# A change to a kernel

A Trainium2 kernel in raw Bass. Each change is traced through the code before it is run; then its result is given, and at the end why.

## The inputs

From the reference program:

~~~python
D_MODEL = 1024
BATCH = 1
SEQ = 512
DEPTH = 2
GRID_W = 64
ROPE_THETA = 500000.0
Q_BLOCK = 128
A_HEADS = 4
A_HEAD_DIM = 64
A_ROT = A_HEAD_DIM // 4
A_Q = A_HEADS * 2 * A_HEAD_DIM
A_K = A_HEADS * 2 * A_HEAD_DIM
A_V = A_HEADS * 2 * A_HEAD_DIM
B_HEADS = 8
B_NOPE = 64
B_ROPE = 32
B_V = 64
B_Q_RANK = 256
B_KV_RANK = 128
C_HEADS = 16
C_HEAD_DIM = 64
C_WIDTH = C_HEADS * C_HEAD_DIM
NA_ROWS = 8
NA_COLS = 16
N_GROUPS = 4
EXPERTS_PER_GROUP = 8
N_EXPERTS = N_GROUPS * EXPERTS_PER_GROUP
TOP_K = 2
D_EXPERT = 512
MOE_BLOCK = 128
DN_ALPHA = (2 * DEPTH) ** 0.25
DN_BETA = (8 * DEPTH) ** -0.25
LN_EPS = 1e-5
RMS_EPS = 1e-6
EVEN_IN = A_Q + A_K + A_V + B_Q_RANK + B_KV_RANK + B_ROPE
EVEN_SPLITS = (A_Q, A_Q + A_K, A_Q + A_K + A_V, A_Q + A_K + A_V + B_Q_RANK,
               A_Q + A_K + A_V + B_Q_RANK + B_KV_RANK)
EVEN_OUT = A_HEADS * 2 * A_HEAD_DIM + B_HEADS * B_V
N_EVEN = (DEPTH + 1) // 2
N_ODD = DEPTH // 2
RET_HEADS = 4
RET_DK = 128
RET_DV = 128
def setup_inputs(seed=0):
    out = dict(first_inputs(seed))
    for name, value in second_inputs(seed + 1).items():
        if name != "x":
            out[name + "_2"] = value
    return out
def setup_inputs(seed=0):
    import zlib
    import numpy as np
    out = dict(_drawn_inputs(seed))
    spreads = {}
    factors = {'even_lam_k2': 3.022,
     'even_subln_g': 4.19,
     'even_q_norm_g': 8.0,
     'even_kv_norm_g': 6.708,
     'odd_rel_bias': 8.0,
     'b_router_group': 7.7,
     'b_router_expert': 4.487,
     'norm_ffn_2': 3.04,
     'gdn_out_gain_2': 6.839,
     'lru_b_a_2': 200.0,
     'lru_b_x_2': 64.0,
     'ffn_conv_b_2': 5.498,
     'norm_final_2': 25.707,
     'lru_conv_b_2': 8.0,
     'lru_w_a_2': 3.055}
    for name, (base, spread) in spreads.items():
        noise = np.random.default_rng([zlib.crc32(name.encode()), seed]).standard_normal(out[name].shape)
        drawn = base * np.exp(spread * noise) if base else spread * noise
        out[name] = __import__('jax').numpy.asarray(drawn.astype(out[name].dtype))
    for name, factor in factors.items():
        out[name] = (out[name] * factor).astype(out[name].dtype)
    return out
~~~

## The kernel

This version passes the check below. Parts that the changes do not touch are left out, as marked.

~~~python
from contextlib import ExitStack
import itertools
import math
import concourse.bass as bass
from concourse import mybir
ALU = mybir.AluOpType
ACT = mybir.ActivationFunctionType
F32 = mybir.dt.float32
F32R = mybir.dt.float32r
U32 = mybir.dt.uint32
I32 = mybir.dt.int32
AX_X = mybir.AxisListType.X
P = 128
D = 1024
S = 512
T = S // P
KD = D // P
BANK = 512
# ... lines 19 to 30 left out
SPAN, HANKEL = 32, 39
# ... lines 32 to 34 left out
EXPERTS = GROUPS * PER_GROUP
ROUTES = GROUPS + EXPERTS
TOP_K = 2
CAP = 96
NARROW = 64
# ... lines 40 to 47 left out
BIG = 16896
# ... lines 49 to 57 left out
def shape_constants():
    import numpy as np
    cols, at, n = [], {}, 0
# ... lines 61 to 63 left out
        full = np.zeros((P, a.shape[1]), np.float32)
        full[:a.shape[0]] = a
        cols.append(full)
        at[name] = (n, a.shape[1])
# ... lines 68 to 76 left out
    put("places", np.tile(np.arange(CAP), (P, 1)))
# ... lines 78 to 111 left out
        self.sem, self.seen = sem, {}
    def next(self, eng, k=1):
        self.seen[id(eng)] = self.seen.get(id(eng), 0) + k
        return self.seen[id(eng)]
class Use:
    def __init__(self, bank, n):
        self.bank, self.n = bank, n
class Plan:
    def __init__(self):
        self.uses = [0] * N_BANKS
        self.at = 0
# ... lines 123 to 126 left out
    def take(self, n=1):
        out = []
        for _ in range(n):
            out.append(Use(self.at, self.uses[self.at]))
            self.uses[self.at] += 1
            self.at = (self.at + 1) % N_BANKS
        return out
    def pick(self, bank):
        self.uses[bank] += 1
        return Use(bank, self.uses[bank] - 1)
# ... lines 137 to 147 left out
def build(nc, a, out, stages=99):
    table, where = shape_constants()
    ctx = ExitStack()
    with ctx:
# ... lines 152 to 162 left out
        big = sb_and_rounded("big", [P, BIG])
        X = sb("X", [P, T, D])
        XH = sb_and_rounded("XH", [P, T, D])
# ... lines 166 to 175 left out
        def k(name):
            o, w = where[name]
            return const[:, o:o + w]
        ident = k("ident")
# ... lines 180 to 182 left out
        full = [sem(f"bank{i}_full") for i in range(N_BANKS)]
        drained = [sem(f"bank{i}_drained") for i in range(N_BANKS)]
# ... lines 185 to 188 left out
        dve_done = Signal(sem("dve_done"))
# ... lines 190 to 192 left out
        def signal(name):
            if name not in sig:
                sig[name] = Signal(sem(name))
            return sig[name]
# ... lines 197 to 202 left out
        def ps(u):
            return psum[u.bank]
        plan = Plan()
        U, W = {}, {}
# ... lines 207 to 253 left out
        def plan_windows(first):
# ... lines 255 to 259 left out
            for i in range(groups * T + 3):
# ... lines 261 to 266 left out
                if i >= 3 and i % T == 3 and len(U["o1_T"]) < groups:
                    U["o1_T"].append(plan.pick(banks + len(U["o1_T"]) % 2))
        def plan_moe(l):
            U[f"route{l}"] = [plan.pick(b) for b in ((6, 7, 2, 3), (2, 3, 4, 5))[l]]
            plan.at = (plan.at + T) % N_BANKS
            base = list(plan.uses)
            U[f"moe{l}"] = base
            plan.freed[4] = plan.freed[5] = ("bank", U[f"route{l}"][0])
            plan.freed[1], plan.freed[3] = plan.freed[0], plan.freed[2]
            per_layer = (EXPERTS + 1,) * 2 + (EXPERTS,) * 2 + (EXPERTS - 1,) * 2
            W[f"moe{l}"] = ([l * n for n in per_layer], list(plan.freed))
# ... lines 278 to 283 stand in the diff
        def plan_ffn(l):
            plan_linear(f"ffn{l}_up", KF * FF_COLS, per_chunk=4, dmas=2)
            n = len(DOWN_ROWS)
            W[f"ffn{l}_down"] = [plan.chunk(nk, D, D) for _, nk in DOWN_ROWS]
            U[f"ffn{l}_down"] = plan.take(N_BANKS)
# ... lines 289 to 294 left out
        for i in EVEN_ORDER:
# ... lines 296 to 303 left out
            if i == 1:
                U["ukv"] = plan.take(2 * T)
# ... lines 306 to 308 left out
        plan.freed[0] = ("bank", U["uq"][-1])
        plan.slot = 0
        plan_pairs(plan.at)
        plan_linear("even_o", D)
# ... lines 313 to 318 stand in the diff
            W["qkv"].append(plan.chunk(KD, BANK, BANK))
            U["qkv"].append([])
            for t in range(T):
                if i == 4 and len(U["rel_bias"]) < 2 * T:
                    U["rel_bias"] += plan.take(2)
                U["qkv"][i] += plan.take()
            plan.freed[W["qkv"][i].slot] = ("bank", U["qkv"][i][-1])
        plan_windows(U["qkv"][5][T - 1].bank + 1)
        plan.slot = 2
        plan.freed[0] = ("scores", U["C"]["s"][-1][1])
# ... lines 329 to 334 stand in the diff
        gdn = U["gdn"]
        def dense(p, *tiles):
            for q in tiles:
                if q == 0:
                    W["mix_in"].append(plan.chunk(KD, BANK, BANK))
                    U["mix_in"].append([])
                U["mix_in"][p] += plan.take()
                if q == T - 1:
                    plan.freed[W["mix_in"][p].slot] = ("bank", U["mix_in"][p][q])
# ... lines 344 to 445 left out
        plan.freed[2] = ("bank", gdn[T - 1]["o"])
        W["mix_out"].append(plan.chunk(KD, BANK, BANK))
        U["mix_out"].append([plan.pick(b) for b in (4, 6, 7, 5)])
        plan.freed[0], plan.freed[2] = (("bank", us[-1]) for us in U["mix_out"])
        plan.at = 0
# ... lines 451 to 467 left out
        def carve(spec, base=0):
# ... lines 469 to 523 left out
        M = carve([("XE", (2, D)), ("XET", (2, KD, P)), ("hid", (2, D_EXPERT)), ("YE", (2, D))], 8192)
        M["XN"] = M["XET"]
        M["XET"] = M["XET"][:, :, :, 0:CAP]
        M["XET_lo"] = XH[:, 0:2, :].rearrange("p b (k c) -> p b k c", k=KD)[:, :, :, 0:CAP]
        M["HT_lo"] = XH[:, 2:4, 0:KE * P].rearrange("p b (k c) -> p b k c", k=KE)[:, :, :, 0:CAP]
# ... lines 529 to 534 stand in the diff
        M["YG"] = big[:, 8192:8192 + T * D].rearrange("p (t d) -> p t d", t=T)
        R = carve([("A", (T, TOP_K, EXPERTS)), ("tmp", (T, TOP_K, EXPERTS)), ("M", (T, EXPERTS)), ("L", (T, EXPERTS)),
                   ("LP", (T, 8)), ("g8", (T, 8)), ("e8", (T, 8)), ("v8", (T, 8)), ("sel", (T, 8, GROUPS)), ("Mc", (T + 1, EXPERTS)),
                   ("n", (EXPERTS,)), ("row", (EXPERTS,))], 15616)
        N_ = carve([("GR", (T, 512)), ("GD", (T, 512)), ("QKVT", (12, S)), ("VR", (T, 512)), ("RQK", (T, 1024))])
        N_["rt"] = lnp[:, :, :].rearrange("p a b -> p (a b)").rearrange("p (a h d) -> p a h d", a=4, d=HEAD // 2)
        N_["QKT"] = big[:, 0:2048].rearrange("p (b a s) -> p b a s", b=2, a=2)
        N_["sc"] = big[:, 2048:3328]
# ... lines 543 to 552 left out
        G = {"gm": by_head(lnp[:, 0, 0:512]), "dec": by_head(lnp[:, 0, 512:1024]), "eg": by_head(lnp[:, 1, 0:512]),
# ... lines 554 to 578 left out
        x_lo_T = big[:, 3 * T * D:4 * T * D].rearrange("p (k s) -> p k s", k=KD)
# ... lines 580 to 588 left out
        for name, rows in (("ln1_g", 16), ("ln1_b", 16), ("ln2_g", 16), ("ln2_b", 16), ("norm_mix_2", 16), ("norm_ffn_2", 16),
                           ("lru_conv_b_2", 8), ("lru_b_a_2", 8), ("lru_b_x_2", 8), ("lru_lambda_2", 8),
                           ("lru_conv_w_2", 32), ("gdn_conv_w_2", 48), ("ffn_conv_w_2", 6 * KF * 2), ("ffn_conv_b_2", 2 * KF * 2)):
# ... lines 592 to 623 left out
        grp, gw, gsum, ediff = stat(T), stat(T), stat(T), stat(T)
        gdiff, ohg = stat(T, GROUPS), stat(T, GROUPS)
        ek, pos2, over, keep, slotf, wts, wtmp = (stat(T, TOP_K) for _ in range(7))
# ... lines 627 to 701 left out
        def _(sp):
# ... lines 703 to 721 left out
            def load_experts(l):
                n0, freed = W[f"moe{l}"]
                base = U[f"moe{l}"]
# ... lines 725 to 730 left out
                def next_gate_up(e):
                    w = expert_at(e + 1)
                    for (b, js), n in zip(((2, GATE), (3, UP)), halves_used(l, e)):
                        sp.wait_ge(signal("half_used").sem, n)
                        expert_half(w, js[0])
                        sp.wait_ge(full[b], e + (base[b] + 1))
                        expert_half(w, js[1])
                def next_down(e):
# ... lines 739 to 741 left out
                    sp.wait_ge(full[6], e + base[6])
# ... lines 743 to 757 left out
                for j in DOWN:
                    if j == DOWN[0]:
                        sp.wait_ge(signal("half_used").sem, halves_used(l, EXPERTS - 1)[0])
                    else:
                        sp.wait_ge(full[2], base[2] + EXPERTS)
                    sp.dma_start(last_down(expert_raw, j), w[j % 2]).then_inc(half_loaded[j - 4], 16)
                with sp.If(overflow(sp) > 0):
                    for b in (2, 3, 6):
                        sp.wait_ge(full[b], base[b] + EXPERTS)
# ... lines 767 to 787 left out
            sp.dma_start(X[:, :, :], a["x"][0].rearrange("(t p) d -> p t d", p=P)).then_inc(signal("x_loaded").sem, 16)
# ... lines 789 to 793 left out
            if on(5):
# ... lines 795 to 797 left out
                for i, told in ((0, "v2_low"), (1, "v2_high")):
# ... lines 799 to 804 left out
                    for half in range(2):
                        rows = slice(64 - 64 * half, P - 64 * half)
                        sp.dma_start(C["V2"][i][64 * half:64 * half + 64, :, :], C["H"][rows, half:half + 3, cols]).then_inc(signal(told).sem, 16)
# ... lines 808 to 825 left out
        def _(pool):
# ... lines 827 to 856 left out
            def rows_through(l):
                base = U[f"moe{l}"]
# ... lines 859 to 863 left out
                def scatter(e):
                    for b in (5, 6):
                        pool.wait_ge(drained[b], base[b] + e + 1)
                    pool.indirect_dma_start(
                        expert_rows, bass.IndirectOffsetOnAxis(ap=used[0:slots_of(e), e:e + 1], axis=0), M["YE"][0:slots_of(e), e % 2, :], None,
                        bounds_check=EXPERTS * CAP - 1, oob_is_err=False,
                    ).then_inc(signal(f"y_stored{e % 2}").sem, 16)
                pool.wait_ge(signal("used_ready").sem, l + 1)
                pool.wait_ge(signal("rows_sent").sem, 16 * T * TOP_K * (l + 1))
                gather(1)
                for e in range(EXPERTS):
                    if e >= 2:
                        scatter(e - 2)
                    if e + 2 < EXPERTS:
# ... lines 878 to 889 stand in the diff
                        ).then_inc(signal(f"rows_back{t}").sem, 16)
            pool.memset(ones[:, :], 1.0).then_inc(signal("ones_ready").sem, 1)
# ... lines 892 to 915 left out
            if on(4):
                pool.wait_ge(signal("rows_zeroed").sem, signal("rows_zeroed").next(pool, 16))
                pool.wait_ge(signal("x_normed").sem, signal("x_normed").next(pool, T))
# ... lines 919 to 930 left out
            if on(6):
                pool.wait_ge(signal("x_normed").sem, signal("x_normed").next(pool, 2 * T))
# ... lines 933 to 963 left out
            if on(9):
                pool.wait_ge(signal("xh_ready").sem, 2 * T)
# ... lines 966 to 971 left out
            if on(11):
                pool.wait_ge(signal("xh_ready").sem, 4 * T)
# ... lines 974 to 976 left out
        def _(act):
# ... lines 978 to 1012 left out
            def tiles_T(name):
                for i, u in enumerate(U[name]):
                    t, b = divmod(i, 2)
                    act.wait_ge(full[u.bank], u.n + 1)
# ... lines 1017 to 1024 stand in the diff
                act.wait_ge(act_done.sem, act_done.next(act))
                act.activation(XH[:, t, :], X[:, t, :], ACT.Square, bias=neg_mean[:, t:t + 1], accum_out=ssq[:, 20 + t:21 + t]).then_inc(
                    signal("x_moments").sem, 1)
                act.wait_ge(signal("x_moments").sem, signal("x_moments").next(act))
# ... lines 1029 to 1062 left out
                        act.wait_ge(drained[u.bank], u.n + 1)
            def negated(j, bias):
                return act.activation(C["raw"][:, :, j // 2, :, j % 2 * 4:j % 2 * 4 + 4], bias.rearrange("p (j h r) -> p h r j", j=4, h=C_HEADS), ACT.Copy, scale=-1.0)
            def early_bias():
                for half in range(2):
                    act.wait_ge(signal(f"y_stored{half}").sem, 16 * (EXPERTS // 2))
                for j in range(EARLY_BIAS):
                    u = U["rel_bias"][j]
                    act.wait_ge(full[u.bank], u.n + 1)
                    act.activation(C["early_bias"][j], ps(u)[:, :], ACT.Copy).then_inc(drained[u.bank], 1)
            def qk_bands(g):
# ... lines 1074 to 1205 left out
            def experts(l):
                base, us = U[f"moe{l}"], U[f"route{l}"]
                n0, freed = W[f"moe{l}"]
                def wait_use(sems, b, e):
                    act.wait_ge(sems[b], e + (base[b] + 1))
# ... lines 1211 to 1231 left out
                def round_last(j):
                    act.wait_ge(half_loaded[j - 4], 16 * (n0[j - 4] + EXPERTS + 1))
                    act.activation(one_pass(last_down(expert_hi, j)), last_down(expert_raw, j), ACT.Copy).then_inc(
# ... lines 1235 to 1241 stand in the diff
                def stage_0():
                    silu(0, 0)
# ... lines 1244 to 1297 left out
                stage(2 * h + 3, 1, h + 1, last=True)
                out_rows(EXPERTS - 1, 1, EXPERTS // 2 - 1, True)
                with act.If(overflow(act) > 0):
                    with act.Fori(0, EXPERTS) as i:
                        for t in range(T):
# ... lines 1303 to 1308 stand in the diff
                act.activation(y_sq, X[:, t, :], ACT.Square, accum_out=ssq[:, t:t + 1]).then_inc(signal("x_ssq").sem, 1)
                act.wait_ge(signal("x_ssq").sem, signal("x_ssq").next(act))
# ... lines 1311 to 1341 left out
            for name in chan_at:
# ... lines 1343 to 1345 left out
                done = 0
# ... lines 1347 to 1416 left out
                round_chunk(W["even_o"][1])
            if on(3):
# ... lines 1419 to 1433 stand in the diff
                windows()
                round_chunk(W["odd_o"][1])
# ... lines 1436 to 1452 stand in the diff
                        u = U["mix_in"][p][t]
                        act.wait_ge(full[u.bank], u.n + 1)
                        act.activation(dst[:, t, :], ps(u)[:, :], how).then_inc(drained[u.bank], 1)
                        act.wait_ge(drained[u.bank], u.n + 1)
                def conv_silu(p, m):
                    u = U["mix_in"][p][m]
# ... lines 1459 to 1637 left out
            if on(9):
# ... lines 1639 to 1685 left out
                early, last = range(0, KD // 2), range(KD // 2, KD)
# ... lines 1687 to 1720 left out
        def _(pe):
# ... lines 1722 to 1937 left out
            def turn_tile(name, src, t, told):
                pe.wait_ge(signal(told).sem, signal(told).next(pe))
                for b in range(2):
# ... lines 1941 to 1943 left out
                    for j in range(4):
                        kk = 4 * b + j
                        ins = pe.transpose(ps(u)[:, j * P:(j + 1) * P], src[:, t, kk * P:(kk + 1) * P], ident)
# ... lines 1947 to 1950 left out
            def keep_warm(v, n):
                if v.n:
                    pe.wait_ge(drained[v.bank], v.n)
                for _ in range(n):
# ... lines 1955 to 1960 stand in the diff
                    pe.wait_ge(drained[u.bank], u.n)
                pe.wait_ge(signal("shift_ready").sem, signal("shift_ready").next(pe))
                for i in range(4):
                    for half in range(2):
                        at = shift(j)[:, 3 - i, 4 - 4 * half:12 - 4 * half, :].rearrange("p r c -> p (r c)")
                        ins = pe.matmul(ps(u)[:, P * i:P * i + P], at, rel_sb[:, P * half:P * half + P], start=(half == 0), stop=(half == 1))
# ... lines 1967 to 2024 left out
            def first_chunk_by_tile(name, turned, src, told, lo_at, fillers):
                keep_warm(U[turned][0], fillers)
                turn_tile(turned, src, 0, told)
                for t in range(T):
                    turned_tile(turned, t)
                    linear_chunk(W[name][0], U[name][0], lo_at=lo_at, tiles=(t,),
                                 between=(lambda: turn_tile(turned, src, t + 1, told)) if t + 1 < T else None)
# ... lines 2032 to 2048 left out
                ins = pe.matmul(ps(u)[:, 0:2 * EXPERTS], k("before"), R["M"][:, 2 * q:2 * q + 2, :].rearrange("p t e -> p (t e)"), start=False, stop=True)
                ins.then_inc(full[u.bank], 1)
            def first_rows(l, q):
                base = U[f"moe{l}"]
                pe.wait_ge(signal("first_marked").sem, signal("first_marked").next(pe))
                for b in range(2):
                    if q == 0:
                        pe.wait_ge(drained[b], base[b])
# ... lines 2057 to 2067 left out
                turn_tile(normed, X, 0, "x_normed")
                linear_chunk(c, us, tiles=(T - 1,), lo_at=lo_at, hi_at=hi_at)
                turn_tile(normed, X, 1, "x_normed")
                logits(l, 0)
                turn_tile(normed, X, 2, "x_normed")
                logits(l, 1)
                turn_tile(normed, X, 3, "x_normed")
# ... lines 2075 to 2083 left out
            def experts(l):
                base = U[f"moe{l}"]
                us = U[f"route{l}"]
                def wait_use(sems, b, e, more=0):
                    pe.wait_ge(sems[b], e + (base[b] + more))
# ... lines 2089 to 2204 left out
                with pe.If(overflow(pe) > 0):
                    for b in range(7):
                        pe.wait_ge(drained[b], base[b] + EXPERTS)
# ... lines 2208 to 2235 left out
            def first_T_by_halves(c, us, tiles, name):
                for half in range(2):
# ... lines 2238 to 2241 left out
                    at, ts = slice(2 * half * P, 2 * (half + 1) * P), slice(2 * half, 2 * half + 2)
# ... lines 2243 to 2250 left out
                            turn_tile(name, XH, T - 1, "xh_ready")
# ... lines 2252 to 2276 left out
                                turn_tile(into, XH, t - 1, "xh_ready")
# ... lines 2278 to 2310 left out
            for q, u in enumerate(U["ukv"]):
# ... lines 2312 to 2314 left out
                pe.matmul(ps(u)[:, :], E["latT"][2][:, t * P:(t + 1) * P], E["ukv_w"][:, h * BANK:(h + 1) * BANK], start=True, stop=True).then_inc(full[u.bank], 1)
# ... lines 2316 to 2320 left out
                mixer_out("even_o", "o0_T", 0, hi_at=lambda t, kk: XT[:, kk, t * P:(t + 1) * P] if kk < KD // 2 else pair_hi(kk - KD // 2)[:, t * P:(t + 1) * P])
            if on(4):
# ... lines 2323 to 2331 stand in the diff
                    for j in range(EARLY_BIAS + 2 * t, min(EARLY_BIAS + 2 * t + 2, 2 * T)):
                        rel_bias(j)
# ... lines 2334 to 2336 left out
                    linear_chunk(W["qkv"][4], U["qkv"][4], tiles=(t,), hi_at=feature_rows(x_hi_B), lo_at=feature_rows(XT))
                linear_chunk(W["qkv"][5], U["qkv"][5], tiles=range(T - 1), hi_at=feature_rows(x_hi_B), lo_at=feature_rows(XT))
                for us in U["qkv"][0:4]:
# ... lines 2340 to 2342 left out
                linear_chunk(W["qkv"][5], U["qkv"][5], tiles=(T - 1,), hi_at=feature_rows(x_hi_B), lo_at=feature_rows(XT))
                windows()
                mixer_out("odd_o", "o1_T", 1, feature_rows(x_hi_B))
# ... lines 2346 to 2352 stand in the diff
                def written(u):
                    pe.wait_ge(drained[u.bank], u.n + 1)
                def dense(p, *tiles):
                    c, us = W["mix_in"][p], U["mix_in"][p]
# ... lines 2357 to 2369 left out
                def ret_scores(h):
# ... lines 2371 to 2373 left out
                    for kc, u in enumerate(r["s"]):
                        free(u)
                        pe.matmul(ps(u)[:, 0:S - kc * P], N_["QKT"][:, h % 2, 1, kc * P:(kc + 1) * P], N_["QKT"][:, h % 2, 0, kc * P:S], start=True, stop=True).then_inc(
                            full[u.bank], 1)
                def ret_out(h):
# ... lines 2379 to 2382 left out
                    for t in range(T):
                        for kc in range(t + 1):
                            at = sc_at[kc] + (t - kc) * P
# ... lines 2386 to 2649 left out
        def _(dve):
# ... lines 2651 to 2707 left out
                    signal("x_normed").sem, 1)
                dve.wait_ge(signal("x_normed").sem, signal("x_normed").next(dve))
# ... lines 2710 to 2768 left out
                dve.scalar_tensor_tensor(x, X[:, t, :], rstd[:, T + t:T + t + 1], gain_row, ALU.mult, ALU.mult).then_inc(signal("xh_ready").sem, 1)
                dve.wait_ge(signal("xh_ready").sem, signal("xh_ready").next(dve))
# ... lines 2771 to 2868 left out
            def shifted(j):
                if j >= EARLY_BIAS + 2:
                    dve.wait_ge(full[U["rel_bias"][j - 2].bank], U["rel_bias"][j - 2].n + 1)
                at = hankel[:, SPAN - 4 - 4 * j:]
                at = bass.AP(at.tensor, at.offset, [at.ap[0], [1, 4], [HANKEL, 12], [1, 16]])
# ... lines 2874 to 2961 left out
                dve.tensor_tensor(R["M"][:, ts, :], R["A"][:, ts, 0, :], R["A"][:, ts, 1, :], ALU.add).then_inc(dve_done.sem, 1)
# ... lines 2963 to 2995 left out
            def done():
                dve.wait_ge(dve_done.sem, dve_done.next(dve))
            key, most, list_row, spare_row = (R["L"][:, i, :] for i in range(4))
            n_most, row_most, back, which = (gsum[:, i:i + 1] for i in range(4))
# ... lines 3000 to 3005 left out
            def fullest(l):
# ... lines 3007 to 3012 left out
                dve.tensor_reduce(n_most, key[:, 1:EXPERTS], AX_X, ALU.min).then_inc(dve_done.sem, 1)
                done()
                dve.tensor_scalar(most, key, n_most, None, ALU.is_equal).then_inc(dve_done.sem, 1)
                done()
                dve.scalar_tensor_tensor(R["n"], most, -float(CAP - NARROW), count, ALU.mult, ALU.add).then_inc(drained[u.bank], 1)
# ... lines 3018 to 3020 left out
                dve.tensor_reduce(which, spare_row, AX_X, ALU.add).then_inc(dve_done.sem, 1)
                done()
                dve.tensor_scalar(back, which, -1.0, 1.0, ALU.mult, ALU.add).then_inc(dve_done.sem, 1)
# ... lines 3024 to 3026 left out
                dve.tensor_copy(order[0:1, 1:2], which[0:1, :]).then_inc(dve_done.sem, 1)
                done()
            def lists(l):
                dve.scalar_tensor_tensor(list_row, R["row"], -float(NO_ROW), k("row_or_none"), ALU.mult, ALU.add).then_inc(dve_done.sem, 1)
# ... lines 3031 to 3035 left out
                dve.tensor_tensor(back, list_row[:, 1:2], row_most, ALU.subtract).then_inc(dve_done.sem, 1)
# ... lines 3037 to 3041 left out
            def bounds(l):
                dve.tensor_scalar(R["n"][:, 0:1], R["n"][:, 0:1], -float(CAP - NARROW), None, ALU.add).then_inc(dve_done.sem, 1)
                done()
                dve.tensor_reduce(n_most, R["n"], AX_X, ALU.max).then_inc(dve_done.sem, 1)
                done()
                dve.tensor_scalar(n_most, n_most, -float(NARROW), 0.0, ALU.add, ALU.max).then_inc(dve_done.sem, 1)
                done()
                dve.tensor_copy(n_over[0:1, 0:1], n_most[0:1, :]).then_inc(dve_done.sem, 1)
                done()
                dve.tensor_scalar(keep, ek, 0.0, None, ALU.is_equal).then_inc(dve_done.sem, 1)
                done()
                dve.scalar_tensor_tensor(wtmp, ek, which, keep, ALU.is_equal, ALU.add).then_inc(dve_done.sem, 1)
                done()
                dve.tensor_scalar(wtmp, wtmp, float(CAP - NARROW), float(NARROW), ALU.mult, ALU.add).then_inc(dve_done.sem, 1)
                done()
                dve.tensor_tensor(over, pos2, wtmp, ALU.is_ge).then_inc(dve_done.sem, 1)
                done()
                dve.tensor_scalar(keep, over, -1.0, 1.0, ALU.mult, ALU.add).then_inc(dve_done.sem, 1)
                done()
                dve.tensor_tensor(gath.rearrange("p (t j) -> p t j", t=T), slotf, keep, ALU.mult).then_inc(signal("slots_ready").sem, 1)
                dve.wait_ge(signal("slots_ready").sem, signal("slots_ready").next(dve))
            def gate_weights(l):
# ... lines 3064 to 3066 left out
                dve.reciprocal(gw, gsum).then_inc(dve_done.sem, 1)
# ... lines 3068 to 3073 left out
                dve.tensor_tensor(wts[:, :, 0], gw, gsum, ALU.mult).then_inc(dve_done.sem, 1)
                dve.wait_ge(dve_done.sem, dve_done.next(dve))
                dve.tensor_tensor(wts[:, :, 1], wts[:, :, 0], ediff, ALU.mult).then_inc(dve_done.sem, 1)
                dve.wait_ge(dve_done.sem, dve_done.next(dve))
                dve.tensor_tensor(slotf, wts, over, ALU.mult).then_inc(dve_done.sem, 1)
                dve.wait_ge(dve_done.sem, dve_done.next(dve))
                dve.tensor_tensor(wts, wts, keep, ALU.mult).then_inc(dve_done.sem, 1)
# ... lines 3081 to 3091 left out
            def experts(l):
                base = U[f"moe{l}"]
                def wait_use(sems, b, e):
                    dve.wait_ge(sems[b], e + (base[b] + 1))
# ... lines 3096 to 3105 left out
                def rest_of_half(e, j, early=False):
                    dve.wait_ge(signal("half_rounded").sem, nth_split(l, e, j, early))
                    dve.tensor_tensor(one_pass(expert_raw(j)), expert_raw(j), parts(expert_hi(j)), ALU.subtract).then_inc(signal("half_split").sem, 1)
                def rest_of_last(e, j):
                    dve.wait_ge(signal("half_rounded").sem, nth_split(l, e, j, last=True))
                    dve.tensor_tensor(one_pass(last_down(expert_raw, j)), last_down(expert_raw, j), parts(last_down(expert_hi, j)), ALU.subtract).then_inc(
                        signal("half_split").sem, 1)
                def rows_T(e, half):
                    for b in range(2):
                        dve.wait_ge(signal("rows_rounded").sem, e * 2 + (2 * EXPERTS * l + b + 1))
                        dve.tensor_tensor(one_pass(rest_rows(e, half)[:, 4 * b:4 * b + 4, :]), rows_of(psum[b], 4, slots_of(e)), parts(whole_rows(e, half)[:, 4 * b:4 * b + 4, :]), ALU.subtract).then_inc(drained[b], 1)
                def hidden_T(e, half):
                    dve.wait_ge(signal("hidden_rounded").sem, e + (EXPERTS * l + 1))
                    dve.tensor_tensor(one_pass(rest_hidden(e, half)), turned_hidden(e), parts(whole_hidden(e, half)), ALU.subtract).then_inc(drained[4], 1)
# ... lines 3120 to 3130 left out
                def stage_1():
                    for c in range(0, P, NARROW):
                        dve.tensor_tensor(M["both"][:, c:c + NARROW], ident[:, 0:NARROW], ident[:, NARROW:P], ALU.add).then_inc(signal("both_ready").sem, 1)
# ... lines 3134 to 3141 left out
                def stage(e, half, down=True, last=False):
# ... lines 3143 to 3160 left out
                    if not last:
# ... lines 3162 to 3165 left out
                dve.wait_ge(signal("rows_sent").sem, signal("rows_sent").next(dve, 16 * T * TOP_K))
                for t in range(T):
                    dve.tensor_scalar(X[:, t, :], X[:, t, :], ALPHA, None, ALU.mult).then_inc(dve_done.sem, 1)
# ... lines 3169 to 3174 stand in the diff
                    stage(i * 2 + 2, 0)
                stage(EXPERTS - 1, 1, last=True)
                with dve.If(overflow(dve, waits=False) > 0):
# ... lines 3178 to 3180 left out
                    dve.tensor_tensor(R["M"], R["tmp"][:, :, 0, :], R["tmp"][:, :, 1, :], ALU.add).then_inc(late_n.sem, 1)
                    dve.wait_ge(late_n.sem, late_n.next(dve))
                    with dve.Fori(0, EXPERTS) as e:
                        for t in range(T):
# ... lines 3185 to 3190 left out
                            for j in range(2):
                                x = X[:, t, j * BANK:(j + 1) * BANK]
                                dve.scalar_tensor_tensor(x, psum[3 + j][:, :], R["M"][:, t, bass.ds(e, 1)], x, ALU.mult, ALU.add).then_inc(
# ... lines 3194 to 3206 stand in the diff
                if bias is None:
                    dve.tensor_scalar(dst, ps(u)[:, :], taps[-1], None, ALU.mult).then_inc(dve_done.sem, 1)
# ... lines 3209 to 3212 left out
                for d in range(1, n):
                    ins = dve.scalar_tensor_tensor(dst[:, d:S], ps(u)[:, 0:S - d], taps[n - 1 - d], dst[:, d:S], ALU.mult, ALU.add)
# ... lines 3215 to 3222 left out
            def log1p(dst, e, w, ln, tmp):
                dve.tensor_scalar(tmp, w, 1.0, 1e-30, ALU.subtract, ALU.max).then_inc(dve_done.sem, 1)
# ... lines 3225 to 3231 left out
                dve.tensor_scalar(dst, w, 1.0, None, ALU.is_equal).then_inc(dve_done.sem, 1)
# ... lines 3233 to 3237 left out
            def ffn(l):
                chunks = W[f"ffn{l}_up"] + W[f"ffn{l}_down"]
                n = 0
                for i, us in enumerate(U[f"ffn{l}_up"]):
                    rest_of_chunk(chunks[i + 1])
                    for m in range(2):
# ... lines 3244 to 3251 left out
                        if n < 7:
                            cut(act_hi(n), F_["act"][:, n, :])
                            dve.tensor_tensor(one_pass(F_["act"][:, n, :]), F_["act"][:, n, :], parts(act_hi(n)), ALU.subtract).then_inc(
# ... lines 3255 to 3258 left out
                for n in range(7, KF):
# ... lines 3260 to 3264 left out
                    dve.tensor_tensor(one_pass(F_["act"][:, n, :]), F_["act"][:, n, :], parts(act_hi(n)), ALU.subtract).then_inc(
# ... lines 3266 to 3311 left out
            dve.tensor_tensor(lam[:, 2:3], lam[:, 1:2], lam[:, 0:1], ALU.subtract).then_inc(dve_done.sem, 1)
# ... lines 3313 to 3328 left out
            if on(4):
                route(0)
                experts(0)
                dve.wait_ge(signal("hankel_loaded").sem, signal("hankel_loaded").next(dve, 16))
# ... lines 3333 to 3344 stand in the diff
            if on(5):
                for c in W["qkv"][1:5]:
# ... lines 3347 to 3349 left out
                u = U["qkv"][3][T - 1]
                dve.wait_ge(full[u.bank], u.n + 1)
                dve.wait_ge(signal("hi_banded").sem, signal("hi_banded").next(dve, KD))
                for kk in range(KD):
                    dve.tensor_copy(one_pass(bands(XT[:, kk, :])), parts(grid(x_lo_T[:, kk, :]))).then_inc(signal("lo_banded").sem, 1)
# ... lines 3355 to 3365 left out
                residual("odd_o", ALPHA)
            if on(6):
# ... lines 3368 to 3384 stand in the diff
                cut(ba_hi, ba_w[:, :, :])
                dve.tensor_tensor(one_pass(ba_w[:, :, :]), ba_w[:, :, :], parts(ba_hi), ALU.subtract).then_inc(
# ... lines 3387 to 3417 left out
                def gdn_exponents(t):
# ... lines 3419 to 3425 left out
                    dve.tensor_tensor(gcol8[:, 1, :], cum[:, :, P - 1], gcol8[:, 0, :], ALU.subtract).then_inc(dve_done.sem, 1)
                    dve.wait_ge(dve_done.sem, dve_done.next(dve))
                    dve.tensor_tensor(G["dec"], cum, rep(gcol8[:, 0, :], 2, P), ALU.subtract).then_inc(dve_done.sem, 1)
# ... lines 3429 to 3431 left out
                def gdn_weighed(t):
# ... lines 3433 to 3435 left out
                    at = G["attnT"][t]
                    dve.tensor_tensor(at, by_head(ps(u)[:, :]), G["dec"], ALU.mult).then_inc(drained[u.bank], 1)
# ... lines 3438 to 3444 left out
                def gdn_decayed(t):
                    at = G["attnT"][t]
                    dve.tensor_tensor(at, at, rep(k("upto"), 1, GDN_HEADS), ALU.mult).then_inc(signal("attn_ready").sem, 1)
# ... lines 3448 to 3457 left out
                def first_level(ts):
                    for t in ts:
                        dve.tensor_tensor(G["InvT"][t], rep(ident, 1, GDN_HEADS), G["first"][t % 2], ALU.subtract).then_inc(dve_done.sem, 1)
                        dve.wait_ge(dve_done.sem, dve_done.next(dve))
                    for t in ts:
                        u = gdn[t]["turn0"]
                        dve.wait_ge(full[u.bank], u.n + 1)
                        dve.tensor_tensor(G["Inv"][t], rep(ident, 1, GDN_HEADS), by_head(ps(u)[:, :]), ALU.subtract).then_inc(drained[u.bank], 1)
# ... lines 3466 to 3473 left out
                def updates(l, ts):
                    for t in ts:
                        u = gdn[t][f"inv{l}"]
                        dve.wait_ge(full[u.bank], u.n + 1)
                        dve.tensor_tensor(G["InvT"][t], G["InvT"][t], by_head(ps(u)[:, :]), ALU.subtract).then_inc(drained[u.bank], 1)
                        dve.wait_ge(drained[u.bank], u.n + 1)
                def new_values(t):
# ... lines 3481 to 3484 left out
                    if t in (1, 2):
                        dve.tensor_tensor(G["S"], G["S"], rep(decay[:, t, :], 2, P), ALU.mult).then_inc(dve_done.sem, 1)
                        dve.wait_ge(dve_done.sem, dve_done.next(dve))
                def new_state(t):
                    u = gdn[t]["s"]
                    dve.wait_ge(full[u.bank], u.n + 1)
                    if t == 0:
                        dve.tensor_copy(G["S"], by_head(ps(u)[:, :])).then_inc(drained[u.bank], 1)
                    else:
                        dve.tensor_tensor(G["S"], G["S"], by_head(ps(u)[:, :]), ALU.add).then_inc(drained[u.bank], 1)
# ... lines 3495 to 3507 left out
                def rest_of_y(t):
                    u = gdn[t]["y"]
                    dve.wait_ge(signal("xt_rounded").sem, signal("xt_rounded").next(dve))
                    dve.tensor_tensor(one_pass(by_head(XH[:, t, 512:1024])), by_head(ps(u)[:, :]), parts(XT[:, 4:8, tokens(t)]), ALU.subtract).then_inc(
# ... lines 3512 to 3764 left out
~~~

## The check

Each version is built for the chip and then run in the instruction-level simulator with its race detector on. The run must end, and the outputs must be finite and agree with the reference within bounds. A version can fail by a data race, a semaphore race, a deadlock, NaN or inf, wrong values, a read of memory that it has not written, or a refusal by the build. The simulator fills memory that was never written with NaN and refuses most reads of bytes that still belong to an earlier tile.

## Change 1, to the kernel above

~~~diff
--- before.py
+++ after.py
@@ -278,6 +278,7 @@
             for b in range(7):
                 plan.uses[b] += EXPERTS
             plan.uses[7] += EXPERTS - WIDE_EXPERTS
+            U[f"last{l}"] = plan.pick(0)
             plan.freed[0] = ("bank", Use(6, base[6] + EXPERTS - 2))
             plan.freed[2] = ("bank", Use(6, base[6] + EXPERTS - 1))
             plan.slot = 0
@@ -313,6 +314,7 @@
         U["ln10_T"] = plan.take(KD)
         plan_moe(0)
         U["rel_bias"] = plan.take(EARLY_BIAS)
+        U["combined0"] = plan.take(2 * T)
         U["ln20_T"] = plan.take(KD)
         W["qkv"], U["qkv"] = [], []
         for i in range(6):
@@ -329,6 +331,7 @@
         plan_linear("odd_o", D)
         U["ln11_T"] = plan.take(KD)
         plan_moe(1)
+        U["combined1"] = plan.take(2 * T)
         U["rms0_T"] = plan.take(KD)
         W["mix_in"], U["mix_in"] = [], []
         U["ret"], U["l2"], U["gdn"] = [{} for _ in range(RET_HEADS)], [None] * 2 * GDN_HEADS, [{} for _ in range(T)]
@@ -529,6 +532,9 @@
         M["HN"] = XH[:, 2:4, KE * P:2 * KE * P].rearrange("p b (k c) -> p b k c", k=KE)
         M["HT"] = M["HN"][:, :, :, 0:CAP]
         M["both"] = big[:, 15360:15360 + P]
+        M["shares"] = big[:, 1024:1024 + T * TOP_K * P].rearrange("p (t j q) -> p t j q", t=T, j=TOP_K)
+        M["last"] = big[:, 3072:3072 + T * NARROW].rearrange("p (t c) -> p t c", t=T)
+        M["last_T"] = big[0:NARROW, 3328:3328 + S]
         M["sel"] = big[:, 12288:12288 + T * CAP].rearrange("p (t c) -> p t c", t=T)
         M["lhid"] = big[:, 12288:12288 + D_EXPERT]
         M["lHT"] = big[:, 12800:12800 + KE * P].rearrange("p (k c) -> p k c", k=KE)
@@ -878,12 +884,14 @@
                         pool.wait_ge(full[1], base[1] + e + 1)
                         gather(e + 2)
                 scatter(EXPERTS - 2)
-                scatter(EXPERTS - 1)
             def from_experts(l):
                 pool.wait_ge(signal("slots_ready").sem, signal("slots_ready").next(pool))
                 for half in range(2):
-                    pool.wait_ge(signal(f"y_stored{half}").sem, 16 * (EXPERTS // 2) * (l + 1))
+                    pool.wait_ge(signal(f"y_stored{half}").sem, 16 * (EXPERTS // 2 - half) * (l + 1))
+                pool.wait_ge(full[3], U[f"moe{l}"][3] + EXPERTS)
                 for t in range(T):
+                    if t == 2:
+                        pool.wait_ge(full[6], U[f"moe{l}"][6] + EXPERTS)
                     for j, dst in enumerate((XH[:, t, :], M["YG"][:, t, :])):
                         pool.indirect_dma_start(
                             dst, None, expert_rows, bass.IndirectOffsetOnAxis(ap=gath[:, TOP_K * t + j:TOP_K * t + j + 1], axis=0),
@@ -1017,8 +1025,9 @@
                     act.activation(XT[:, 4 * b:4 * b + 4, t * P:(t + 1) * P], ps(u)[:, :].rearrange("p (k c) -> p k c", k=4), ACT.Copy).then_inc(
                         drained[u.bank], 1)
                     act.wait_ge(drained[u.bank], u.n + 1)
-            def moments(t):
-                act.wait_ge(signal("x_combined").sem, signal("x_combined").next(act))
+            def moments(l, t):
+                u = U[f"combined{l}"][2 * t + 1]
+                act.wait_ge(drained[u.bank], u.n + 1)
                 act.activation(XH[:, t, :], X[:, t, :], ACT.Copy, accum_out=ssq[:, 16 + t:17 + t]).then_inc(act_done.sem, 1)
                 act.wait_ge(act_done.sem, act_done.next(act))
                 act.activation(neg_mean[:, t:t + 1], ssq[:, 16 + t:17 + t], ACT.Copy, scale=-1.0 / D).then_inc(act_done.sem, 1)
@@ -1235,7 +1244,7 @@
                         signal("half_rounded").sem, 1)
                 def out_rows(e, half, n, checked):
                     if checked:
-                        act.wait_ge(signal(f"y_stored{half}").sem, n * 16 + 16 * (EXPERTS // 2) * l)
+                        act.wait_ge(signal(f"y_stored{half}").sem, n * 16 + 16 * (EXPERTS // 2 - half) * l)
                     for h, b in enumerate((5, 6)):
                         wait_use(full, b, e)
                         act.activation(M["YE"][0:slots_of(e), half, h * BANK:(h + 1) * BANK], psum[b][0:slots_of(e), :], ACT.Copy).then_inc(drained[b], 1)
@@ -1303,6 +1312,10 @@
                             act.wait_ge(late(l, "up"), i * T + (t + 1))
                             act.activation(M["lhid"], psum[0][:, :], ACT.Silu).then_inc(late(l, "silu"), 1)
                     act.wait_ge(late(l, "added"), EXPERTS * T)
+            def marks_T(l):
+                u = U[f"last{l}"]
+                act.wait_ge(full[u.bank], u.n + 1)
+                act.activation(M["last_T"], ps(u)[0:NARROW, :], ACT.Copy).then_inc(drained[u.bank], 1)
             def square(uses, t):
                 for u in uses[t]:
                     act.wait_ge(drained[u.bank], u.n + 1)
@@ -1419,15 +1432,16 @@
                 tiles_T("ln10_T")
             if on(4):
                 experts(0)
+                marks_T(0)
                 for c in W["qkv"][0:1]:
                     round_chunk(c)
                 early_bias()
-                moments(0)
-                moments(1)
+                moments(0, 0)
+                moments(0, 1)
                 for t in range(T):
                     rounded_tile("ln20_T", t)
                     if t + 2 < T:
-                        moments(t + 2)
+                        moments(0, t + 2)
             if on(5):
                 linear("qkv", C["H"], 3 * D, between=raw_bias)
                 act.wait_ge(signal("x_normed").sem, signal("x_normed").next(act, 2 * T))
@@ -1436,17 +1450,18 @@
                 tiles_T("ln11_T")
             if on(6):
                 experts(1)
+                marks_T(1)
             if on(7):
                 round_chunk(W["mix_in"][0])
                 act.wait_ge(signal("x_normed").sem, signal("x_normed").next(act, T))
-                moments(0)
-                moments(1)
+                moments(1, 0)
+                moments(1, 1)
                 for t in range(T):
                     act.wait_ge(signal("x_normed").sem, signal("x_normed").next(act))
                     act.activation(XH[:, t, :], X[:, t, :], ACT.Square, accum_out=ssq[:, t:t + 1]).then_inc(signal("x_ssq").sem, 1)
                     act.wait_ge(signal("x_ssq").sem, signal("x_ssq").next(act))
                     if t + 2 < T:
-                        moments(t + 2)
+                        moments(1, t + 2)
                     rounded_tile("rms0_T", t)
                 def keep(dst, p, tiles=range(T), how=ACT.Copy):
                     for t in tiles:
@@ -1955,6 +1970,28 @@
                     pe.matmul(ps(v)[:, :], ident, const[:, 0:BANK], start=True, stop=True)
             def feature_rows(ap):
                 return lambda t, kk: ap[:, kk, t * P:(t + 1) * P]
+            def marks_T(l):
+                u = U[f"last{l}"]
+                pe.wait_ge(signal("last_marked").sem, signal("last_marked").next(pe, T * (TOP_K + 1)))
+                pe.wait_ge(drained[u.bank], u.n)
+                for t in range(T):
+                    ins = pe.transpose(ps(u)[0:NARROW, t * P:(t + 1) * P], M["last"][:, t, :], ident)
+                ins.then_inc(full[u.bank], 1)
+            def combine(l, t):
+                base, u = U[f"moe{l}"], U[f"last{l}"]
+                if t == 0:
+                    pe.wait_ge(drained[u.bank], u.n + 1)
+                    for b in (5, 6):
+                        pe.wait_ge(drained[b], base[b] + EXPERTS)
+                us = U[f"combined{l}"][2 * t:2 * t + 2]
+                for c, v in enumerate(us):
+                    pe.wait_ge(drained[v.bank], v.n)
+                    pe.matmul(ps(v)[:, :], M["last_T"][:, t * P:(t + 1) * P], M["YE"][0:NARROW, 1, c * BANK:(c + 1) * BANK], start=True, stop=False)
+                pe.wait_ge(signal(f"rows_back{t}").sem, 16 * TOP_K * (l + 1))
+                for c, v in enumerate(us):
+                    for j, rows in enumerate((XH, M["YG"])):
+                        ins = pe.matmul(ps(v)[:, :], M["shares"][:, t, j, :], rows[:, t, c * BANK:(c + 1) * BANK], start=False, stop=(j == 1))
+                    ins.then_inc(full[v.bank], 1)
             def rel_bias(j):
                 u = U["rel_bias"][j]
                 if u.n:
@@ -2323,9 +2360,12 @@
                 experts(0)
             if on(5):
                 pe.wait_ge(drained[U["rel"][0].bank], U["rel"][0].n + 1)
+                marks_T(0)
                 for j in range(EARLY_BIAS):
                     rel_bias(j)
-                first_chunk_by_tile("qkv", "ln20_T", X, "x_normed", feature_rows(x_lo_T), 9)
+                for t in range(T):
+                    combine(0, t)
+                first_chunk_by_tile("qkv", "ln20_T", X, "x_normed", feature_rows(x_lo_T), 0)
                 for c, us in zip(W["qkv"][1:4], U["qkv"][1:4]):
                     linear_chunk(c, us, lo_at=feature_rows(x_lo_T))
                 for t in range(T):
@@ -2346,7 +2386,11 @@
             if on(6):
                 experts(1)
             if on(7):
-                first_chunk_by_tile("mix_in", "rms0_T", XH, "xh_ready", None, 24)
+                marks_T(1)
+                keep_warm(U["combined1"][0], 4)
+                for t in range(T):
+                    combine(1, t)
+                first_chunk_by_tile("mix_in", "rms0_T", XH, "xh_ready", None, 0)
                 def free(u):
                     if u.n:
                         pe.wait_ge(drained[u.bank], u.n)
@@ -3169,6 +3213,7 @@
                     dve.wait_ge(dve_done.sem, dve_done.next(dve))
                 bounds(l)
                 gate_weights(l)
+                last_weights(l)
                 stage(2, 0, down=False)
                 with dve.Fori(1, EXPERTS // 2 - 1) as i:
                     stage(i * 2 + 1, 1)
@@ -3194,13 +3239,39 @@
                                     late(l, "added" if j else "steps"), 1)
                     dve.wait_ge(late(l, "added"), EXPERTS * T)
                     dve.wait_ge(late(l, "steps"), 2 + EXPERTS * T)
-            def combine(t):
-                dve.wait_ge(signal(f"rows_back{t}").sem, signal(f"rows_back{t}").next(dve, 16 * TOP_K))
-                x = X[:, t, :]
-                dve.scalar_tensor_tensor(x, XH[:, t, :], wts[:, t, 0:1], x, ALU.mult, ALU.add).then_inc(dve_done.sem, 1)
-                dve.wait_ge(dve_done.sem, dve_done.next(dve))
-                dve.scalar_tensor_tensor(x, M["YG"][:, t, :], wts[:, t, 1:2], x, ALU.mult, ALU.add).then_inc(signal("x_combined").sem, 1)
-                dve.wait_ge(signal("x_combined").sem, signal("x_combined").next(dve))
+                last_marks(l)
+            def last_weights(l):
+                at, w, match, place_at = grp, gw, keep, wtmp
+                dve.tensor_scalar(n_most, which, float(EXPERTS - 1), float(2 - EXPERTS), ALU.is_equal, ALU.mult).then_inc(dve_done.sem, 1)
+                done()
+                dve.tensor_scalar(n_most, n_most, float(EXPERTS - 1), None, ALU.add).then_inc(dve_done.sem, 1)
+                done()
+                dve.tensor_scalar(match, ek, n_most, None, ALU.is_equal).then_inc(dve_done.sem, 1)
+                done()
+                dve.scalar_tensor_tensor(place_at, pos2, 1.0, match, ALU.add, ALU.mult).then_inc(dve_done.sem, 1)
+                done()
+                dve.scalar_tensor_tensor(at, place_at[:, :, 0], -1.0, place_at[:, :, 1], ALU.add, ALU.add).then_inc(dve_done.sem, 1)
+                done()
+                dve.tensor_tensor(match, match, wts, ALU.mult).then_inc(dve_done.sem, 1)
+                done()
+                dve.tensor_tensor(w, match[:, :, 0], match[:, :, 1], ALU.add).then_inc(dve_done.sem, 1)
+                done()
+                dve.tensor_tensor(wts, wts, match, ALU.subtract).then_inc(dve_done.sem, 1)
+                done()
+            def last_marks(l):
+                for t in range(T):
+                    dve.tensor_scalar(M["last"][:, t, :], k("places")[:, 0:NARROW], grp[:, t:t + 1], gw[:, t:t + 1], ALU.is_equal, ALU.mult).then_inc(
+                        signal("last_marked").sem, 1)
+                for t in range(T):
+                    for j in range(TOP_K):
+                        dve.tensor_scalar(M["shares"][:, t, j, :], ident, wts[:, t, j:j + 1], None, ALU.mult).then_inc(signal("last_marked").sem, 1)
+            def combine(l, t):
+                for c in range(2):
+                    u = U[f"combined{l}"][2 * t + c]
+                    dve.wait_ge(full[u.bank], u.n + 1)
+                    x = X[:, t, c * BANK:(c + 1) * BANK]
+                    dve.tensor_tensor(x, x, ps(u)[:, :], ALU.add).then_inc(drained[u.bank], 1)
+                    dve.wait_ge(drained[u.bank], u.n + 1)
             def conv(dst, u, taps, bias=None, told=None):
                 dve.wait_ge(full[u.bank], u.n + 1)
                 n = len(taps)
@@ -3333,12 +3404,12 @@
                 for j in range(EARLY_BIAS):
                     shifted(j)
                 rest_of_chunk(W["qkv"][0])
-                combine(0)
-                combine(1)
+                combine(0, 0)
+                combine(0, 1)
                 norm_tile(0, neg_mean[:, 0:1])
                 for t in range(T):
                     if t + 2 < T:
-                        combine(t + 2)
+                        combine(0, t + 2)
                     rest_of_tile("ln20_T", t, x_lo_T)
                     if t + 1 < T:
                         norm_tile(t + 1, neg_mean[:, t + 1:t + 2])
@@ -3368,17 +3439,17 @@
                 route(1)
                 experts(1)
                 rest_of_chunk(W["mix_in"][0])
-                combine(0)
-                combine(1)
+                combine(1, 0)
+                combine(1, 1)
                 norm_tile(0, neg_mean[:, 0:1])
-                combine(2)
+                combine(1, 2)
                 scaled_tile(0)
                 for t in range(T):
                     if t + 1 < T:
                         norm_tile(t + 1, neg_mean[:, t + 1:t + 2])
                     rest_of_tile("rms0_T", t)
                     if t + 3 < T:
-                        combine(t + 3)
+                        combine(1, t + 3)
                     if t + 1 < T:
                         scaled_tile(t + 1)
             if on(7):
~~~

### Trace

1. Hunks, in the diff's order.
- `plan_moe`: `U["last{l}"] = plan.pick(0)`, one more use of bank 0 per layer.
- Plan: `U["combined0"]` and `U["combined1"]`, 2*T = 8 bank uses each.
- `M["shares"]` big 1024..2048, `M["last"]` 3072..3328, `M["last_T"]` 3328..3840 on 64 partitions.
- Pool: `scatter(EXPERTS - 1)` removed. `from_experts` waits on `y_stored1` for one store fewer per layer, plus `full[3]` and `full[6]`.
- ACT `moments(l, t)` waits on `drained` of a combined bank instead of `x_combined`.
- ACT `out_rows`: the layer offset becomes `16 * (EXPERTS // 2 - half) * l`.
- ACT `marks_T` added, with new calls in `on(4)` and `on(6)`.
- PE `marks_T` and `combine` added, with new calls and fewer warm-up fillers.
- DVE `last_weights` and `last_marks` added; `combine` now adds a PSUM bank to X.

2. Stores on `y_stored1`. `scatter(e)` increments `signal(f"y_stored{e % 2}")` by 16. The loop `for e in range(EXPERTS): if e >= 2: scatter(e - 2)` gives scatter(0) at e=2, scatter(14) at e=16 and scatter(29) at e=31. After it, `scatter(EXPERTS - 2)` gives 30. The even half gets 0, 2, ..., 30, which is 16 stores or 256. The odd half gets 1, 3, ..., 29, which is 15 stores or 240. Before the change the odd half also had 31 and reached 256.

3. Do all waits on `y_stored` follow the new count?
- `from_experts`: layer 0 waits 16*16 = 256 and 16*15 = 240; layer 1 waits 512 and 480. These agree.
- `out_rows(EXPERTS - 1, 1, EXPERTS // 2 - 1, True)`: in layer 0 it waits 15*16 = 240, reached by the store of expert 29. In layer 1 it waits 240 + 240 = 480. This agrees.
- `early_bias`: `for half in range(2): act.wait_ge(signal(f"y_stored{half}").sem, 16 * (EXPERTS // 2))`. No hunk alters it. It waits for 256 on both halves, and half 1 reaches only 240 in layer 0.

4. Can that wait be met later? `early_bias()` is called in ACT's `on(4)` block, after `experts(0)`, `marks_T(0)` and `round_chunk`, and before `moments(0, 0)`. The next increments on `y_stored1` are the stores of layer 1, whose scatter(1) would bring it to 256. Pool issues that scatter after `pool.wait_ge(drained[b], base[b] + e + 1)` for b in (5, 6), and those drains are made by ACT's `out_rows` in `experts(1)`, later on the same ACT stream. Pool also reaches layer 1 only after `x_normed` at 2*T, and DVE's `norm_tile(0, neg_mean[:, 0:1])` needs `neg_mean`, which ACT writes in `moments`. Everything that could raise the semaphore stands behind the blocked ACT wait. No other printed line increments `y_stored1`. The cycle holds on every schedule: ACT waits for a sixteenth odd store that needs ACT.

5. Does anything stop the run before ACT gets there? `marks_T(0)` waits `full` of the last use. PE `marks_T` waits `last_marked` at T * (TOP_K + 1) = 12, and `last_marks` gives 4 + 8 = 12. PE's preceding wait on `drained[U["rel"][0].bank]` was there before. ACT's wait then closes. The overflow branch uses big 12288..13312 (lhid, lHT) and the R tables from 15616 up, apart from YE at 13312..15360, so the late path does not destroy YE.

6. Gathers overlapping the last expert. `M["XE"]` is 8192..10240, XET 10240..12288, hid 12288..13312 and YE 13312..15360. YG at 8192..12288 covers XE and XET, whose last readers are the transposes and the gate and up matmuls. `full[3]` at base+32 marks the up product of expert 31. The Trainium skill states that matmuls start and complete in program order, so earlier PE reads are finished at that point. Whether gate precedes up is in lines left out. XH[:, 2:4] holds HT_lo, read by the down matmuls, and `if t == 2` waits `full[6]` at base+32. XH[:, 0:2] is XET_lo, covered by `full[3]`. This appears sound.

7. PE `combine`. In each bank one matmul with `start=True` covers all 512 columns, then two accumulate. The Trainium skill says that the first matmul clears the bits of its bank and later ones add, and each group has its own bank. `last_T` [64, 128] against YE [64, 512] contracts 64 slots. Slots without a token get weight 0. Would a NaN row spoil the sum? ACT already copies YE [0:slots_of(e)] out of PSUM, and `rows_zeroed` suggests that the DRAM rows start finite, but the gather's lines are left out. For rows of the unscattered expert, the gathered stale contents are multiplied by a share of 0.

8. `last_weights` reads `which`, defined as `gsum[:, 3:4]`, after `gate_weights`. Is it still intact? `bounds` has written `n_most`, which is `gsum[:, 0:1]`, and `gate_weights` then does `reciprocal(gw, gsum)` over all four columns. So gsum has to be refilled in lines 3064 to 3066 for the weights to be right, and column 3 would go with it. The comparison with 31 would then presumably fail and `n_most` be 31 always. That is wrong only where the fullest of experts 1 to 31 is 31 and expert 1 runs last. The deciding lines are left out, and the fault would depend on the data.

9. DVE `combine`: `tensor_tensor(x, x, ps(u), ALU.add)` has one PSUM input and one SBUF input, which the skill's limit of one PSUM tensor input allows. `moments` waits on `drained` of use 2*t+1. DVE waits for use 2*t to drain before that one, so both halves are complete.

10. Weighing. The stale wait in `early_bias` is certain and is met in layer 0, before any output. The possible loss of `which` would show only as values at the end, and only for certain routings. The forecast is that ACT stops for ever at `y_stored1 >= 256` with the semaphore at 240, that DVE and PE stop behind the missing moments, and that the run ends as a deadlock.

Verdict before the run: it deadlocks (chance of passing: 2 in 100).

### Result

The version deadlocked.

~~~text
DeadlockException: Deadlock detected!
simulate(): machine quiescent with 42 timeline(s) still parked — deadlock:
  core 0 I-1164: parked on SemWait { wait: SyncWait { sync_type: semaphore, id: 166, ant_name: Some("x_moments"), wait_mode: sem_ge_imm, wait_value: Some(1), wait_reg: None }, receive_overhead_ns: 35 }
  core 0 I-17444: parked on SemWait { wait: SyncWait { sync_type: semaphore, id: 155, ant_name: Some("rstd_ready"), wait_mode: sem_ge_imm, wait_value: Some(7), wait_reg: None }, receive_overhead_ns: 11 }
  core 0 I-2615: parked on SemWait { wait: SyncWait { sync_type: semaphore, id: 165, ant_name: Some("y_stored1"), wait_mode: sem_ge_imm, wait_value: Some(256), wait_reg: None }, receive_overhead_ns: 4 }
  core 0 I-341: parked on SemWait { wait: SyncWait { sync_type: semaphore, id: 101, ant_name: Some("bank1_full"), wait_mode: sem_ge_imm, wait_value: Some(66), wait_reg: None }, receive_overhead_ns: 0 }
  core 0 I-7158: parked on SemWait { wait: SyncWait { sync_type: semaphore, id: 110, ant_name: Some("bank2_drained"), wait_mode: sem_ge_imm, wait_value: Some(65), wait_reg: None }, receive_overhead_ns: 29 }
[cut]
~~~

## Trying a fix

Steps 3 and 4 found it: I-2615, parked on `y_stored1` for 256, matches the wait in `early_bias` that still counts sixteen odd stores, while layer 0 now makes fifteen, 240. That wait needs `- half`; putting the scatter back would undo the change.

~~~diff
--- before.py
+++ after.py
@@ -1075,5 +1075,5 @@
             def early_bias():
                 for half in range(2):
-                    act.wait_ge(signal(f"y_stored{half}").sem, 16 * (EXPERTS // 2))
+                    act.wait_ge(signal(f"y_stored{half}").sem, 16 * (EXPERTS // 2 - half))
                 for j in range(EARLY_BIAS):
                     u = U["rel_bias"][j]
~~~

The wait becomes 256 and 240, both reached in layer 0, so ACT goes on to `moments`. The new risk is that `C["early_bias"]`, placed in left-out lines, might cover `M["YE"]`, which `combine` still reads. That is unlikely, because `x_lo_T` covers those columns of `big` and is filled while the early bias is likely still needed. The likely loss of `which` from step 8 would show only when expert 31 is the fullest of experts 1 to 31. Chance of passing: 73 in 100.

The patched version passed the check.

The run confirms that asking 256 and 240 clears the deadlock, and no second fault showed on these inputs; the patched version was not run on a chip. The patch cures the fault and gives up no part of the change. Where `C["early_bias"]` lies, and whether it is needed while `x_lo_T` is filled, was guessed from left-out lines. Whether these inputs reach the case in which the possible loss of `which` matters is not printed. If it is lost, `gate_weights` has overwritten it before `last_weights` runs, so it could be kept elsewhere before `gate_weights`.

## Why change 1 failed

The rule is arithmetic from the code: a wait must not exceed the increments that can precede it. Before the change, `scatter(EXPERTS - 1)` gave the odd half its sixteenth store, and that store let the wait in `early_bias` close. A chip would hang as well (not run): the same count is short there.

The trace in hindsight. Steps 2 to 4 decided it. One number in step 4 is false: "only after `x_normed` at 2*T". Pool has already advanced its count by T in `on(4)`, so the printed `next(pool, 2 * T)` makes the wait at least 3*T = 12, not 8; the cycle stands.

Step 6 (order of gate and up), step 7 (finite gathered rows) and step 8 (`gsum` refilled) rested on left-out lines. The patched version keeps all that code and passes, so those doubts did no harm on these inputs in the simulator. Step 8's possible loss of `which` stays in the patched version and is unsettled for a routing whose fullest expert is 31.

To carry over. When a change removes one increment of a counted semaphore, list every wait on that semaphore on every engine, including f-string names in helpers that the diff does not touch, and recount each against the increments that can now precede it: the odd half still reaches 480 by the end of layer 1, but only 240 can come before the wait in `early_bias`.
